# A change to a kernel

A Trainium2 kernel in raw Bass. Each change is traced through the code before it is run; then its result is given, and at the end why.

## The inputs

From the reference program:

~~~python
D_MODEL = 1024
BATCH = 1
SEQ = 1024
DEPTH = 1
N_HEADS_ATTN = 8
N_KV_HEADS = 2
GQA_GROUP = N_HEADS_ATTN // N_KV_HEADS
HEAD_DIM = 64
D_ATTN = N_HEADS_ATTN * HEAD_DIM
D_KV = N_KV_HEADS * HEAD_DIM
N_CONV_GROUPS = 8
D_CONV = D_MODEL - D_ATTN
CONV_WIDTH = 3
CMP_BLOCK = 32
CMP_STRIDE = 16
CMP_HIDDEN = 2 * HEAD_DIM
SEL_BLOCK = 64
SEL_TOPK = 16
WINDOW = 512
Q_CHUNK = 64
D_FF = 2816
FFN_CONV_WIDTH = 3
EPS = 1e-6
NEG = -1e30
BIG = 1e30
PROJ_WIDTHS = [D_ATTN] + [D_KV] * 6 + [3 * N_HEADS_ATTN] + [D_CONV] * 3
W_IN_COLS = sum(PROJ_WIDTHS)
kernel_name = "hymba_nsa_shortconv_convffn"
_drawn_inputs = setup_inputs
def setup_inputs(seed: int = 0) -> dict:
    key = jax.random.key(seed)
    ks = jax.random.split(key, 24)
    nrm = lambda k, shape, s: jax.random.normal(k, shape, jnp.float32) * s
    gain = lambda k, shape: 1.0 + 0.02 * jax.random.normal(k, shape, jnp.float32)
    L = DEPTH
    return {
        "x": nrm(ks[0], (BATCH, SEQ, D_MODEL), 1.0),
        "norm_mix_g": gain(ks[1], (L, D_MODEL)),
        "w_in": nrm(ks[2], (L, D_MODEL, W_IN_COLS), D_MODEL ** -0.5),
        "pos_ck": nrm(ks[3], (L, CMP_BLOCK, HEAD_DIM), 0.1),
        "w_ck1": nrm(ks[4], (L, CMP_BLOCK * HEAD_DIM, CMP_HIDDEN), (CMP_BLOCK * HEAD_DIM) ** -0.5),
        "w_ck2": nrm(ks[5], (L, CMP_HIDDEN, HEAD_DIM), CMP_HIDDEN ** -0.5),
        "pos_cv": nrm(ks[6], (L, CMP_BLOCK, HEAD_DIM), 0.1),
        "w_cv1": nrm(ks[7], (L, CMP_BLOCK * HEAD_DIM, CMP_HIDDEN), (CMP_BLOCK * HEAD_DIM) ** -0.5),
        "w_cv2": nrm(ks[8], (L, CMP_HIDDEN, HEAD_DIM), CMP_HIDDEN ** -0.5),
        "conv_mix_w": nrm(ks[9], (L, CONV_WIDTH, D_CONV), CONV_WIDTH ** -0.5),
        "norm_out_attn_g": gain(ks[10], (L, D_ATTN)),
        "norm_out_conv_g": gain(ks[11], (L, D_CONV)),
        "w_out": nrm(ks[12], (L, D_ATTN + D_CONV, D_MODEL), (D_ATTN + D_CONV) ** -0.5),
        "norm_ffn_g": gain(ks[13], (L, D_MODEL)),
        "w_gate": nrm(ks[14], (L, D_MODEL, D_FF), D_MODEL ** -0.5),
        "w_up": nrm(ks[15], (L, D_MODEL, D_FF), D_MODEL ** -0.5),
        "ffn_conv_w": nrm(ks[16], (L, FFN_CONV_WIDTH, D_FF), FFN_CONV_WIDTH ** -0.5),
        "ffn_conv_b": nrm(ks[17], (L, D_FF), 0.01),
        "w_down": nrm(ks[18], (L, D_FF, D_MODEL), D_FF ** -0.5),
        "norm_final_g": gain(ks[19], (D_MODEL,)),
    }
def setup_inputs(seed=0):
    import zlib
    import numpy as np
    out = dict(_drawn_inputs(seed))
    spreads = {}
    factors = {'pos_ck': 8.0,
     'norm_out_attn_g': 14.555,
     'norm_out_conv_g': 14.884,
     'norm_ffn_g': 4.824,
     'ffn_conv_b': 28.11,
     'norm_final_g': 8.034}
    for name, (base, spread) in spreads.items():
        noise = np.random.default_rng([zlib.crc32(name.encode()), seed]).standard_normal(out[name].shape)
        drawn = base * np.exp(spread * noise) if base else spread * noise
        out[name] = __import__('jax').numpy.asarray(drawn.astype(out[name].dtype))
    for name, factor in factors.items():
        out[name] = (out[name] * factor).astype(out[name].dtype)
    return out
~~~

## The kernel

This version passes the check below. Parts that the changes do not touch are left out, as marked.

~~~python
import numpy as np
import concourse.bass as bass
from concourse import mybir
from contextlib import ExitStack
F32 = mybir.dt.float32
F32R = mybir.dt.float32r
BF16 = mybir.dt.bfloat16
ALU = mybir.AluOpType
ACT = mybir.ActivationFunctionType
AX = mybir.AxisListType
P = 128
D = 1024
T = 1024
KT = D // P
TT = T // P
BANK = 512
HALVES = T // BANK
HEADS, KV, DH = 8, 2, 64
GROUP = HEADS // KV
# ... lines 20 to 22 left out
NCMP = (T - CMP_BLOCK) // CMP_STRIDE + 1
CW = 64
# ... lines 25 to 28 left out
CONV_T = 4
EPS = 1e-6
NEG = -1e30
AR = 10
MR = 6
N_CONV = 3 * CONV_T
N_QKV = HEADS * DH // P + 3 * KV + 1
N_IN = N_CONV + N_QKV
N_OUT = D // P
OUT0 = N_IN
FFN0 = OUT0 + N_OUT
N_UNITS = FFN0 + 3 * FT
RING = 3
P_GMIX, P_GOUT, P_GFFN, P_GFIN = 0, 8, 16, 24
# ... lines 43 to 50 left out
M_ID, M_DIAG, M_EDGE, M_CMP = 0, GROUP * P, (GROUP + 1) * P, (GROUP + 2) * P
NMASK = M_CMP + TT * P
class Steps:
    def __init__(self, eng, sem):
        self.eng, self.sem, self.base, self.local, self.stack = eng, sem, 0, 0, []
    def add(self, ins):
        ins.then_inc(self.sem, 1)
        self.local += 1
    def settle(self):
        self.eng.wait_ge(self.sem, self.base + self.local)
# ... lines 61 to 63 left out
        self.base, self.local = start + per * i, 0
# ... lines 65 to 67 left out
        self.base, self.local = start, per * trips
def key_tiles(i):
    return [(0, j) for j in range(i + 1)] + [(1, j) for j in range(max(0, i - WT), i + 1)] + [(2, 0)]
STEPS = [(i, br, j) for i in range(TT) for br, j in key_tiles(i)]
NS = len(STEPS)
def hybrid_layer(nc, xT, w_units, w_cmp1, w_cmp2, params_d, consts_d, masks_d, alibi_q, alibi_k, outT):
    with ExitStack() as ctx:
        def sb(name, shape, dt=F32):
            return ctx.enter_context(nc.sbuf_tensor(name, shape, dt))
        def sem(name):
            return ctx.enter_context(nc.semaphore(name))
        params = sb("params", [P, NPAR])
        consts = sb("consts", [P, NCON])
        masks = sb("masks", [P, NMASK], BF16)
        w2c = sb("w2c", [P, 2, DH])
        raw = sb("raw", [P, RING, 1024])
        wh = sb("wh", [P, RING, 1024], F32R)
        wl = sb("wl", [P, RING, 1024], F32R)
        F1 = sb("F1", [P, 15, 1024])
# ... lines 87 to 93 stand in the diff
        hidc = sb("hidc", [P, 2, CW])
        posb = sb("posb", [P, 2])
        PS = ctx.enter_context(nc.psum_tensor("PS", [P, 8, BANK], F32))
        def par(c, n=1):
            return params[:, c:c + n] if isinstance(c, int) else params[:, bass.ds(c, n)]
        ident = consts[:, C_ID:C_ID + P]
        ones = consts[:, C_ONE:C_ONE + P]
        def pair(p):
            return PS[:, 2 * p:2 * p + 2, :].rearrange("p a b -> p (a b)")
        Q0, GATE, KV0, Y0, X1 = 0, 4, 5, 11, 5
        U_S, CU_S, CT_S, SQ_S, ACCY = 5, 6, 7, 8, 9
        RF = R1[:, :, :].rearrange("p a b -> p (a b)")
        KCMP, KSEL, KWIN, KEYS = 64, P, P + T, P + 2 * T
# ... lines 107 to 110 left out
        QA = piece(GROUP * T).rearrange("p (i h q) -> p i h q", h=GROUP, q=P)
        QB = piece(GROUP * T).rearrange("p (i h q) -> p i h q", h=GROUP, q=P)
        KA, KB = piece(KEYS), piece(KEYS)
        NV, VW = 2 * TT + 1, DH + 2
        VH = piece(NV * VW).rearrange("p (j d) -> p j d", d=VW)
        VL = piece(NV * VW).rearrange("p (j d) -> p j d", d=VW)
        MH, ML = piece(P), piece(P)
        EB, PTH, PTL = ([buf[:, b // 2, 512 * (b % 2):512 * (b % 2 + 1)] for b in range(4)] for buf in (raw, wh, wl))
        OT = [PBm[:, :, :].rearrange("p a b -> p (a b)")[0:DH + 1, 512 * br:512 * (br + 1)] for br in range(3)]
        RB = PBm[:, :, :].rearrange("p a b -> p (a b)")[:, 0:1024]
# ... lines 121 to 126 stand in the diff
        masks_in = sem("masks_in")
        x_in, aq_in = [sem(f"x_in{k}") for k in range(KT)], sem("aq_in")
        x1_in, out_done = sem("x1_in"), sem("out_done")
        unit_in = [sem(f"unit_in{s}") for s in range(RING)]
        unit_hi, unit_lo, unit_done = sem("unit_hi"), sem("unit_lo"), sem("unit_done")
        dve_step = sem("dve_step")
        sq_ready, acc_ready = sem("sq_ready"), sem("acc_ready")
        ss_ready, ss_read, rt_ready, diag_ready, rb_ready = (sem("ss_ready"), sem("ss_read"), sem("rt_ready"),
                                                             sem("diag_ready"), sem("rb_ready"))
        h_ready, h_hi_ready, h_lo_ready = sem("h_ready"), sem("h_hi_ready"), sem("h_lo_ready")
        v_copied, clear_ready, acc_clear = sem("v_copied"), sem("clear_ready"), sem("acc_clear")
# ... lines 138 to 142 left out
        pos_ready, posb_ready = sem("pos_ready"), sem("posb_ready")
# ... lines 144 to 152 left out
        o_scaled, o_pair, o_ready = sem("o_scaled"), sem("o_pair"), sem("o_ready")
        osq_ready, on_ready, ot_ready, ma_hi, ma_lo = (sem("osq_ready"), sem("on_ready"), sem("ot_ready"),
                                                       sem("ma_hi"), sem("ma_lo"))
# ... lines 156 to 163 left out
        def norm_sums(acc):
            for t in range(TT):
                last = nc.tensor.matmul(PS[:, 6, t:t + 1], acc[:, t * P:(t + 1) * P], ones[:, 0:1],
                                        start=True, stop=True)
            last.then_inc(ss_ready, 1)
        def norm_spread(pe, m):
            pe.wait_ge(diag_ready, m + 1)
            for h in range(HALVES):
                last = nc.tensor.matmul(PS[:, 6 + h, :], ones, RB[:, h * BANK:(h + 1) * BANK],
                                        start=True, stop=True)
            last.then_inc(rb_ready, 1)
        def norm_act(act, m):
            act.wait_ge(ss_read, m + 1 + (m > 1))
            nc.scalar.activation(small[:, 8:16], small[:, 0:8], ACT.Sqrt).then_inc(rt_ready, 1)
        def norm_dve(dve, steps, m, width):
            dve.wait_ge(ss_ready, m + 1)
# ... lines 180 to 183 left out
            nc.vector.tensor_tensor(RB.rearrange("p (t q) -> p t q", t=TT),
                                    ident.rearrange("p (o q) -> p o q", o=1).broadcast_to([P, TT, P]),
                                    small[:, 24:32].rearrange("p (t o) -> p t o", o=1).broadcast_to([P, TT, P]),
                                    ALU.mult).then_inc(diag_ready, 1)
# ... lines 188 to 196 left out
        def load(sp, base, coef, i, k):
            slot, held, n = at(base, coef, i, k)
            sp.wait_ge(unit_lo, n - RING + 1)
            src = w_units[n] if isinstance(n, int) else w_units[bass.ds(n, 1), :, :].rearrange("o p n -> (o p) n")
            sp.dma_start(raw[:, slot, :], src).then_inc(unit_in[slot], 16)
        def split_hi(act, base, coef, i, k, free=False):
            slot, held, n = at(base, coef, i, k)
            act.wait_ge(unit_in[slot], 16 * held)
            if not free and (not isinstance(n, int) or n >= RING):
                act.wait_ge(unit_done, n - RING + 1)
            nc.scalar.activation(wh[:, slot, :], raw[:, slot, :], ACT.Copy).then_inc(unit_hi, 1)
        def split_lo(dve, base, coef, i, k, free=False):
            slot, held, n = at(base, coef, i, k)
            dve.wait_ge(unit_hi, n + 1)
            if not free and (not isinstance(n, int) or n >= RING):
# ... lines 212 to 236 stand in the diff
        CMP_IN_B = [BANK + (P if i >= WT else 0) for i in range(TT)]
        ENDS = [s + 1 for s in range(NS) if s + 1 == NS or STEPS[s + 1][:2] != STEPS[s][:2]]
        STEP_OF_TURN = [ENDS[3 * i + 2] + 2 for i in range(TT)]
        def act_at(par, e, part):
            return R2[:, 4 * par + 2 * e + part, :]
        T1 = [F1[:, 0, :], F1[:, 1, :]]
        SA = [F1[:, 2, :], F1[:, 3, :]]
# ... lines 244 to 248 left out
        def _(sp):
# ... lines 250 to 263 left out
            sp.wait_ge(mc_lo, CONV_T)
# ... lines 265 to 272 left out
            sp.wait_ge(k_hi, 2 * KV)
            sp.wait_ge(k_lo, 4 * KV)
            sp.wait_ge(v_copied, KV)
            sp.wait_ge(ck_ready, 4 * KV)
            sp.wait_ge(hid_ready, 2 * KV)
            for k in range(KT):
                sp.dma_start(F1[:, X1 + k, :], xT[k]).then_inc(x1_in, 16)
            sp.wait_ge(pt_lo, KV * NS)
# ... lines 281 to 283 left out
            with sp.Fori(0, (N_UNITS - 28) // 3) as i:
                for k in range(3):
                    load(sp, 27, 3, i, k)
            load(sp, N_UNITS - 1, 0, 0, 0)
            for k in range(KT):
                sp.wait_ge(out_ready, k + 1)
                sp.dma_start(outT[k], F1[:, X1 + k, :]).then_inc(out_done, 16)
            sp.wait_ge(out_done, 16 * KT)
# ... lines 292 to 302 stand in the diff
            pool.wait_ge(clear_ready, 4)
            nc.gpsimd.memset(f32(VH[:, :, DH:DH + 1]), 1.0).then_inc(clear_ready, 1)
            pool.dma_start(KB[DH:DH + AR + MR, :], alibi_k).then_inc(ak_in, 16)
            with pool.Fori(0, KV) as g:
                pool.dma_start(QB[DH:DH + AR, :, :, :].rearrange("r i h q -> r (i h q)"),
                               alibi_q[bass.ds(g, 1)].rearrange("o r n -> (o r) n")).then_inc(aq_in, 16)
                w = GROUP * DH
                for i in range(TT):
                    pool.wait_ge(o_scaled, TT * g + i + 1)
                    nc.gpsimd.tensor_tensor(OSUM[:, 0:w], OSUM[:, 0:w], OSUM[:, w:2 * w], ALU.add).then_inc(o_pair, 1)
                    pool.wait_ge(o_pair, TT * g + i + 1)
                    nc.gpsimd.tensor_tensor(F1[:, bass.ds(Q0 + 2 * g, 2), i * P:(i + 1) * P],
# ... lines 315 to 321 stand in the diff
                nc.gpsimd.tensor_tensor(h_lo(k), F1[:, k % 2, :], f32(h_hi(k)), ALU.subtract).then_inc(h_lo_ready, 1)
            nc.gpsimd.memset(ACC, 0.0).then_inc(acc_clear, 1)
        @block.scalar
        def _(act):
            for k in range(KT):
                act.wait_ge(x_in[k], 16)
                if k > 2:
                    act.wait_ge(acc_ready, k - 2)
                dst = F1[:, 10, :] if k == 0 else F1[:, 8 + k % 2, :]
# ... lines 331 to 341 stand in the diff
                nc.scalar.activation(F1[:, U_S, :], pair(0), ACT.Copy).then_inc(u_ready, 1)
                split_hi(act, 3, 3, i, 0)
                act.wait_ge(cu_ready, i + 1)
                nc.scalar.activation(F1[:, CT_S, :], F1[:, CU_S, :], ACT.Copy, scale=par(P_CONV + 3 * i + 2))\
                    .then_inc(tap_ready, 1)
                split_hi(act, 4, 3, i, 0)
                act.wait_ge(y_ready, i + 1)
                nc.scalar.activation(F1[:, SQ_S, :], F1[:, bass.ds(Y0 + i, 1), :].rearrange("p o t -> p (o t)"),
                                     ACT.Square).then_inc(ysq_ready, 1)
            def evac(base, coef, i, k, slot):
                _, _, n = at(base, coef, i, k)
                act.wait_ge(unit_done, n + 1)
                nc.scalar.activation(slot, pair(n_pair(base + k)), ACT.Copy).then_inc(qkv_ready, 1)
# ... lines 355 to 358 left out
            split_hi(act, 15, 0, 0, 0)
            evac(13, 0, 0, 0, F1[:, 1, :])
            for k in range(CONV_T):
                act.wait_ge(yn_ready, k + 1)
                nc.scalar.activation(R2[:, k, :], F1[:, Y0 + k, :], ACT.Copy).then_inc(mc_hi, 1)
            with act.Fori(0, 2) as i:
                for k in range(3):
                    split_hi(act, 16, 3, i, k)
                    evac(14, 3, i, k, F1[:, bass.ds(3 * i + k + 2, 1), :].rearrange("p o t -> p (o t)"))
            for n in range(20, 23):
                if n + 2 < 24:
                    split_hi(act, n + 2, 0, 0, 0)
                evac(n, 0, 0, 0, F1[:, n - 12, :])
# ... lines 372 to 381 stand in the diff
                    return F1[half * DH:(half + 1) * DH, bass.ds(KV0 + 3 * g + what, 1), :].rearrange("p o t -> p (o t)")
                def to_compress(dst, half):
                    nc.scalar.activation(dst[0:DH, :], kv_rows(2, half), ACT.Copy).then_inc(ck_ready, 1)
# ... lines 385 to 390 stand in the diff
                    rows = slice((h % 2) * DH, (h % 2 + 1) * DH)
                    src = F1[rows, bass.ds(Q0 + 2 * g + h // 2, 1), :].rearrange("p o (i q) -> p (o i) q", q=P)
                    for dst in (QA[rows, :, h, :], QB[0:DH, :, h, :]):
                        nc.scalar.activation(dst, src, ACT.Copy, scale=DH ** -0.5).then_inc(q_hi, 1)
                to_compress(CK, 0)
                for half in range(2):
                    nc.scalar.activation(KA[half * DH:(half + 1) * DH, KSEL + half * T:KSEL + (half + 1) * T], kv_rows(0, half),
                                         ACT.Copy).then_inc(k_hi, 1)
# ... lines 399 to 401 left out
                for rows in (slice(0, DH), slice(DH, P)):
                    nc.scalar.activation(KA[rows, KCMP:KCMP + NCMP], PS[0:DH, 6, P:P + NCMP], ACT.Copy)\
                        .then_inc(kc_hi, 1)
                for h in range(1, GROUP):
                    queries(h)
                nc.scalar.activation(RB, F1[:, bass.ds(KV0 + 3 * g + 1, 1), :].rearrange("p o t -> p (o t)"), ACT.Copy)\
                    .then_inc(v_copied, 1)
                to_compress(CV, 1)
                act.wait_ge(mt_ready, g + 1)
                nc.scalar.activation(MH[0:96, :], PS[0:96, 0, 0:P], ACT.Copy).then_inc(mt_hi, 1)
                act.wait_ge(vt_ready, g + 1)
                nc.scalar.activation(VH[:, 0:2 * TT, 0:DH].rearrange("p (b j) d -> p b j d", b=2),
                                     pair(2).rearrange("p (j b d) -> p b j d", b=2, d=DH), ACT.Copy).then_inc(v_hi, 1)
# ... lines 415 to 421 stand in the diff
                            act.wait_ge(pv_done, NS * g + s - 3)
                        nc.scalar.activation(PTH[s % 4], PS[:, s % 4, :], ACT.Exp).then_inc(pt_hi, 1)
                        nc.scalar.activation(EB[s % 4], PS[:, s % 4, :], ACT.Exp).then_inc(e_ready, 1)
                    if s - 2 in ENDS and ENDS.index(s - 2) % 3 == 1:
                        n = ENDS.index(s - 2)
                        act.wait_ge(pv_done, NS * g + s - 2)
# ... lines 428 to 443 stand in the diff
                d = n - OUT0
                act.wait_ge(x1_ready, d + 1)
                if not isinstance(d, int) or d:
# ... lines 447 to 453 stand in the diff
                for k in range(3):
                    residual_square(OUT0 + 2, 3, i, k)
            norm_act(act, 2)
            for k in range(KT):
                act.wait_ge(h_ready, KT + k + 1)
                nc.scalar.activation(h_hi(k), F1[:, k % 2, :], ACT.Copy).then_inc(h_hi_ready, 1)
            def gated(base, coef, i, k, e, f, par_pair, down):
                _, _, n = at(base, coef, i, k)
                split_hi(act, base + 2, coef, i, k)
                act.wait_ge(unit_done, n + 1)
                nc.scalar.activation(T1[e], pair(2 * e), ACT.Identity, scale=par(P_FCW + 3 * f + 2), bias=par(P_FCB + f))\
                    .then_inc(g_tap, 1)
                split_hi(act, base + 2, coef, i, k + 1)
# ... lines 467 to 471 left out
                if down is not None:
                    act.wait_ge(unit_done, down)
                nc.scalar.activation(act_at(par_pair, e, 0), SA[e], ACT.Copy).then_inc(a_hi, 1)
# ... lines 475 to 483 left out
            for k in range(KT):
                act.wait_ge(down_added, 10 * KT + k + 1)
                if k > 1:
                    act.wait_ge(acc2_ready, k - 1)
                nc.scalar.activation(SQ[k % 2], F1[:, X1 + k, :], ACT.Square).then_inc(x2sq_ready, 1)
            norm_act(act, 3)
        @block.vector
        def _(dve):
            steps = Steps(dve, dve_step)
            for k in range(1, KT):
                dve.wait_ge(sq_ready, k + 1)
                if k > 1:
                    dve.wait_ge(acc_ready, k - 1)
                nc.vector.tensor_tensor(F1[:, 10, :], F1[:, 10, :], F1[:, 8 + k % 2, :], ALU.add).then_inc(acc_ready, 1)
# ... lines 498 to 508 stand in the diff
                y = F1[:, bass.ds(Y0 + i, 1), :].rearrange("p o t -> p (o t)")
                cu, tap = F1[:, CU_S, :], F1[:, CT_S, :]
                split_lo(dve, 2, 3, i, 0, free=True)
                dve.wait_ge(u_ready, i + 1)
                dve.wait_ge(unit_done, 3 * i + 2)
                nc.vector.tensor_tensor(cu, pair(1), F1[:, U_S, :], ALU.mult).then_inc(cu_ready, 1)
                split_lo(dve, 3, 3, i, 0)
                dve.wait_ge(tap_ready, i + 1)
                dve.wait_ge(cu_ready, i + 1)
                for lag in (1, 2):
                    steps.add(nc.vector.scalar_tensor_tensor(tap[:, lag:], cu[:, 0:T - lag], par(P_CONV + 3 * i + 2 - lag),
                                                             tap[:, lag:], ALU.mult, ALU.add))
                    steps.settle()
                split_lo(dve, 4, 3, i, 0)
                dve.wait_ge(unit_done, 3 * i + 3)
                nc.vector.tensor_tensor(y, pair(2), tap, ALU.mult).then_inc(y_ready, 1)
                dve.wait_ge(ysq_ready, i + 1)
                nc.vector.tensor_tensor(F1[:, ACCY, :], F1[:, ACCY, :], F1[:, SQ_S, :], ALU.add).then_inc(accy_ready, 1)
# ... lines 527 to 531 left out
            for k in range(CONV_T):
                nc.vector.scalar_tensor_tensor(F1[:, Y0 + k, :], F1[:, Y0 + k, :], par(P_GOUT + 4 + k), pair(3),
                                               ALU.mult, ALU.mult).then_inc(yn_ready, 1)
# ... lines 535 to 538 left out
            with dve.Fori(0, 2) as i:
                for k in range(3):
                    split_lo(dve, 16, 3, i, k)
            for n in range(22, 24):
                split_lo(dve, n, 0, 0, 0)
            dve.wait_ge(gexp_ready, 1)
            steps.add(nc.vector.tensor_scalar_add(gates[:, :, :], gates[:, :, :], 1.0))
            steps.settle()
            steps.add(nc.vector.reciprocal(gates[:, :, :], gates[:, :, :]))
            steps.settle()
            for g in range(KV):
                g3 = gates[:, :, (3 * g + 2) * GROUP:(3 * g + 3) * GROUP]
                steps.add(nc.vector.tensor_tensor(g3, g3, consts[:, C_VALID:C_VALID + TT]
# ... lines 552 to 557 stand in the diff
                    rows, other = slice(half * DH, (half + 1) * DH), slice((1 - half) * DH, (2 - half) * DH)
                    cols = slice(KSEL + half * T, KSEL + (half + 1) * T)
                    dve.wait_ge(k_hi, 2 * g + half + 1)
                    nc.vector.tensor_copy(KA[other, cols], f32(KA[rows, cols])).then_inc(k_lo, 1)
                    nc.vector.tensor_tensor(KB[0:DH, cols],
                                            F1[rows, bass.ds(KV0 + 3 * g, 1), :].rearrange("p o t -> p (o t)"),
                                            f32(KA[rows, cols]), ALU.subtract).then_inc(k_lo, 1)
                def queries(h, tiles):
                    e = h % 2
                    rows, other = slice(e * DH, (e + 1) * DH), slice((1 - e) * DH, (2 - e) * DH)
                    dve.wait_ge(q_hi, 2 * GROUP * g + 2 * h + 1)
                    nc.vector.scalar_tensor_tensor(QA[other, tiles, h, :],
                                                   F1[rows, bass.ds(Q0 + 2 * g + h // 2, 1), :]
# ... lines 571 to 577 left out
                nc.vector.tensor_tensor(KB[0:DH, KCMP:KCMP + NCMP], PS[0:DH, 6, P:P + NCMP],
                                        f32(KA[0:DH, KCMP:KCMP + NCMP]), ALU.subtract).then_inc(kc_lo, 1)
# ... lines 580 to 597 left out
                nc.vector.tensor_tensor(ML[0:96, :], PS[0:96, 0, 0:P], f32(MH[0:96, :]), ALU.subtract).then_inc(mt_lo, 1)
                dve.wait_ge(v_hi, g + 1)
                nc.vector.tensor_tensor(VL[:, 0:2 * TT, 0:DH].rearrange("p (b j) d -> p b j d", b=2),
                                        pair(2).rearrange("p (j b d) -> p b j d", b=2, d=DH),
                                        f32(VH[:, 0:2 * TT, 0:DH]).rearrange("p (b j) d -> p b j d", b=2),
                                        ALU.subtract).then_inc(v_lo, 1)
                dve.wait_ge(kc_hi, 3 * g + 3)
                nc.vector.tensor_tensor(VL[KCMP:KCMP + NCMP, 2 * TT, 0:DH], PS[0:NCMP, 7, P:P + DH],
                                        f32(VH[KCMP:KCMP + NCMP, 2 * TT, 0:DH]), ALU.subtract).then_inc(kc_lo, 1)
# ... lines 607 to 615 left out
                def scale(i):
                    steps.settle()
                    if i:
                        dve.wait_ge(o_ready, TT * g + i)
                    nc.vector.tensor_tensor(
                        OSUM.rearrange("p (a n d) -> p a n d", a=2, d=DH), turned[:, :, :, 0:DH],
                        factor.rearrange("p (a n o) -> p a n o", a=2, o=1).broadcast_to([P, 2, 6, DH]), ALU.mult)\
                        .then_inc(o_scaled, 1)
                for s in range(NS + 6):
                    if s < NS:
                        dve.wait_ge(e_ready, NS * g + s + 1)
                        nc.vector.tensor_tensor(PTL[s % 4], EB[s % 4], f32(PTH[s % 4]), ALU.subtract).then_inc(pt_lo, 1)
                    if s - 1 in ENDS and ENDS.index(s - 1) % 3 != 1:
                        n = ENDS.index(s - 1)
                        dve.wait_ge(pv_done, NS * g + s - 1)
                        if n and n % 3 == 0:
                            dve.wait_ge(ot_turned, TT * g + n // 3)
                        nc.vector.tensor_copy(OT[n % 3], PS[0:DH + 1, 4 + n % 2, :]).then_inc(ot_copied, 1)
                    for later, part in ((1, invert), (2, weigh), (3, scale)):
# ... lines 635 to 643 stand in the diff
                o = F1[:, 0:4, t * P:(t + 1) * P]
# ... lines 645 to 651 stand in the diff
            def residual(base, coef, i, k):
                split_lo(dve, base + 2, coef, i, k)
                _, _, n = at(base, coef, i, k)
                d = n - OUT0
                dve.wait_ge(unit_done, n + 1)
                x1 = F1[:, bass.ds(X1 + d, 1), :].rearrange("p o t -> p (o t)")
                nc.vector.tensor_tensor(x1, pair((base + k) % 3), x1, ALU.add).then_inc(x1_ready, 1)
                dve.wait_ge(x1sq_ready, d + 1)
# ... lines 660 to 666 stand in the diff
                for k in range(3):
                    residual(OUT0 + 2, 3, i, k)
            norm_dve(dve, steps, 2, D)
            dve.wait_ge(rb_ready, 3)
            for k in range(KT):
                if k > 1:
                    dve.wait_ge(h_lo_ready, KT + k - 1)
                nc.vector.scalar_tensor_tensor(F1[:, k % 2, :], F1[:, X1 + k, :], par(P_GFFN + k), pair(3),
                                               ALU.mult, ALU.mult).then_inc(h_ready, 1)
            def gated(base, coef, i, k, e, f, par_pair):
                _, _, n = at(base, coef, i, k)
                split_lo(dve, base + 2, coef, i, k)
# ... lines 679 to 683 left out
                nc.vector.scalar_tensor_tensor(T1[e][:, 2:], gate[:, 0:T - 2], par(P_FCW + 3 * f), T1[e][:, 2:],
                                               ALU.mult, ALU.add).then_inc(taps_ready, 1)
                split_lo(dve, base + 2, coef, i, k + 1)
                dve.wait_ge(unit_done, n + 2)
                dve.wait_ge(silu_ready, f + 1)
                nc.vector.tensor_tensor(SA[e], SA[e], pair(2 * e + 1), ALU.mult).then_inc(a_ready, 1)
# ... lines 690 to 692 left out
            def add_down(d, counted, n):
                if d < KT - 1:
                    dve.wait_ge(down_done, counted + d + 1)
                else:
                    dve.wait_ge(unit_done, n)
                x1 = F1[:, X1 + d, :]
                nc.vector.tensor_tensor(x1, pair(DOWN_PAIRS[d]), x1, ALU.add).then_inc(down_added, 1)
# ... lines 700 to 712 left out
            dve.wait_ge(acc_clear, 3)
            for d in range(KT + 1):
                if d < KT:
                    add_down(d, (KT - 1) * 10, N_UNITS)
                if d:
# ... lines 718 to 720 left out
                    nc.vector.tensor_tensor(ACC, ACC, SQ[(d - 1) % 2], ALU.add).then_inc(acc2_ready, 1)
            norm_dve(dve, steps, 3, D)
            dve.wait_ge(rb_ready, 4)
            for k in range(KT):
                nc.vector.scalar_tensor_tensor(F1[:, X1 + k, :], F1[:, X1 + k, :], par(P_GFIN + k), pair(3),
                                               ALU.mult, ALU.mult).then_inc(out_ready, 1)
        @block.tensor
        def _(pe):
            pe.wait_ge(consts_in, 32)
# ... lines 730 to 738 stand in the diff
            unit_matmuls(pe, 12, 0, 0, 0, 0, h_hi, h_lo)
            pe.wait_ge(accy_ready, CONV_T)
            norm_sums(F1[:, ACCY, :])
            pe.wait_ge(cu_ready, CONV_T)
            unit_matmuls(pe, 13, 0, 0, 0, 1, h_hi, h_lo)
            norm_spread(pe, 1)
            pe.wait_ge(y_ready, CONV_T)
            with pe.Fori(0, 3) as i:
                for k in range(3):
                    unit_matmuls(pe, 14, 3, i, k, (14 + k) % 3, h_hi, h_lo)
            pe.wait_ge(qkv_ready, N_QKV)
            for t in range(TT):
                last = nc.tensor.transpose(PS[:, 4 + t // 4, (t % 4) * P:(t % 4 + 1) * P], F1[:, GATE, t * P:(t + 1) * P],
                                           ident)
            last.then_inc(gt_ready, 1)
# ... lines 754 to 756 left out
            pe.wait_ge(mc_lo, CONV_T)
            for kv in range(2):
                for l in range(CMP_BLOCK // 2):
                    c = (P_POSK, P_POSV)[kv] + l
                    last = nc.tensor.matmul(PS[:, 6, kv:kv + 1], W1C[:, kv, l, :], params[:, c:c + 1], start=l == 0,
                                            stop=l == CMP_BLOCK // 2 - 1)
            last.then_inc(pos_ready, 1)
            pe.wait_ge(gexp_ready, 1)
            pe.wait_ge(posb_ready, 1)
            pe.wait_ge(ak_in, 16)
            pe.wait_ge(clear_ready, 5)
            with pe.Fori(0, KV) as g:
                def compressed_hidden(kv, src):
                    pe.wait_ge(ck_ready, 4 * g + 2 * kv + 2)
                    for l in range(CMP_BLOCK // 2):
                        last = nc.tensor.matmul(PS[:, 6 + kv, 0:NCMP], W1C[:, kv, l, :],
                                                src[:, 2 * l:2 * l + CMP_STRIDE * (NCMP - 1) + 1:CMP_STRIDE],
                                                start=l == 0, stop=l == CMP_BLOCK // 2 - 1)
                    last.then_inc(hid_ready, 1)
# ... lines 776 to 793 left out
                for b in range(NR):
# ... lines 795 to 797 left out
                    if i == 0:
                        pe.wait_ge(q_hi, 2 * GROUP * g + 2 * h + 2)
                        pe.wait_ge(q_lo, 2 * GROUP * g + 2 * h + 2)
# ... lines 801 to 817 left out
                    last = mask(bank + 2, b_diag, M_DIAG, P)
                    if not lead:
                        scores(bank + 3, CMP_IN_B[i] - BANK, h, i, KCMP, CW, True)
                        last = mask(bank + 2, CMP_IN_B[i], cmp_mask, CW)
                    last.then_inc(sb_ready, 1)
# ... lines 823 to 827 left out
                for t in range(TT):
                    last = nc.tensor.transpose(PS[:, 4 + t // 4, (t % 4) * P:(t % 4 + 1) * P], RB[:, t * P:(t + 1) * P],
                                               ident)
                last.then_inc(vt_ready, 1)
# ... lines 832 to 836 left out
                def key_scores(s):
                    i, br, j = STEPS[s]
                    if s > 3:
                        pe.wait_ge(e_ready, NS * g + s - 3)
                    out, key = PS[:, s % 4, :], (KSEL, KWIN, 0)[br] + j * P
                    cols = slice(key, key + P)
# ... lines 843 to 847 left out
                    last = nc.tensor.matmul(out, KB[0:DH + AR + MR, cols], flat(QB[0:DH + AR + MR, i, :, :]),
                                            start=False, stop=mask is None)
                    if mask is not None:
                        last = nc.tensor.matmul(out, masks[:, mask:mask + P], masks[:, M_ID:M_ID + GROUP * P],
                                                start=False, stop=True)
                    last.then_inc(st_ready, 1)
                def values(s):
                    i, br, j = STEPS[s]
                    pe.wait_ge(pt_lo, NS * g + s + 1)
                    first, end = s == 0 or STEPS[s - 1][:2] != (i, br), s + 1 in ENDS
# ... lines 858 to 866 left out
                    nc.tensor.matmul(out, VH[:, n, 0:DH + 1], PTL[s % 4], start=False, stop=end).then_inc(pv_done, 1)
                def turn(i):
                    pe.wait_ge(ot_copied, 2 * (TT * g + i + 1))
                    pe.wait_ge(win_copied, TT * g + i + 1)
                    if i:
                        pe.wait_ge(o_scaled, TT * g + i)
                    for n in range(3 * GROUP):
                        last = nc.tensor.transpose(PS[:, 6 + n // 6, (n % 6) * VW:(n % 6) * VW + DH + 1],
                                                   OT[n // GROUP][:, (n % GROUP) * P:(n % GROUP + 1) * P],
                                                   ident[0:DH + 1, 0:DH + 1])
                    last.then_inc(ot_turned, 1)
                key_scores(0)
                key_scores(1)
                key_scores(2)
                pe.wait_ge(v_lo, g + 1)
                pe.wait_ge(kc_lo, 2 * g + 2)
                for s in range(NS + 3):
                    if s + 3 < NS:
                        key_scores(s + 3)
                    if s < NS:
# ... lines 887 to 913 stand in the diff
                for d in range(KT):
                    p = DOWN_PAIRS[d]
                    if d in (0, 4):
                        pe.wait_ge(a_ready, pairs_read[d // 4])
                    if d in (2, 3, 6, 7):
                        pe.wait_ge(down_added, before + d - 1)
                    for a in range(2):
                        w_h, w_l = (w[:, units[a][0], d * P:(d + 1) * P] for w in (wh, wl))
                        for h in range(HALVES):
                            out, cols = PS[:, 2 * p + h, :], slice(h * BANK, (h + 1) * BANK)
                            nc.tensor.matmul(out, w_h, act_at(par_pair, a, 0)[:, cols], start=a == 0, stop=False)
                            nc.tensor.matmul(out, w_h, act_at(par_pair, a, 1)[:, cols], start=False, stop=False)
                        for h in range(HALVES):
                            out, cols = PS[:, 2 * p + h, :], slice(h * BANK, (h + 1) * BANK)
                            last = nc.tensor.matmul(out, w_l, act_at(par_pair, a, 0)[:, cols], start=False, stop=a == 1)
                        if d == KT - 1:
                            last.then_inc(unit_done, 1)
                    if d < KT - 1:
                        last.then_inc(down_done, 1)
# ... lines 933 to 944 left out
            pe.wait_ge(acc2_ready, KT)
# ... lines 946 to 963 left out
def _shape_constants():
# ... lines 965 to 971 left out
    m[:, M_ID:M_ID + GROUP * P] = np.tile(np.eye(P), (1, GROUP))
# ... lines 973 to 994 left out
    for br, cols in enumerate((slice(P, P + T), slice(P + T, P + 2 * T), slice(0, P))):
        ak[[AR + br, AR + 3 + br], cols] = 1.0
    return consts, m, aq, ak
def kernel(x, norm_mix_g, w_in, pos_ck, w_ck1, w_ck2, pos_cv, w_cv1, w_cv2, conv_mix_w, norm_out_attn_g,
# ... lines 999 to 1012 left out
    cols = lambda a, n: np.asarray(a).reshape(n, P).T
# ... lines 1014 to 1017 left out
    first = lambda a: np.asarray(a)[0].reshape(16, P, P).transpose(1, 0, 2).reshape(P, 2, 1024)
# ... lines 1019 to 1032 left out
~~~

## The check

Each version is built for the chip and then run in the instruction-level simulator with its race detector on. The run must end, and the outputs must be finite and agree with the reference within bounds. A version can fail by a data race, a semaphore race, a deadlock, NaN or inf, wrong values, a read of memory that it has not written, or a refusal by the build. The simulator fills memory that was never written with NaN and refuses most reads of bytes that still belong to an earlier tile.

## Change 1, to the kernel above

~~~diff
--- before.py
+++ after.py
@@ -87,7 +87,8 @@
         R1 = sb("R1", [P, 16, 1024], F32R)
         R2 = sb("R2", [P, 8, 1024], F32R)
         PBm = sb("PBm", [P, 2, 768])
-        small = sb("small", [P, 64])
+        small = sb("small", [P, 56])
+        head_ss = sb("head_ss", [P, KV * TT])
         gates = sb("gates", [P, TT, 3 * HEADS])
         nmax = sb("nmax", [P, 3, TT, GROUP])
         coef = sb("coef", [P, 2, 3 * GROUP])
@@ -121,6 +122,7 @@
         CK, CV = raw[:, 1, :], raw[:, 2, :]
         W1C = F1[:, Y0:Y0 + 4, :].rearrange("p a b -> p (a b)").rearrange("p (k l h) -> p k l h", k=2, l=16)
         OSUM = F1[:, GATE, 0:3 * GROUP * DH]
+        SQ_HEADS = F1[:, GATE, 3 * GROUP * DH:].rearrange("p (a b) -> p a b", a=2)
         def f32(ap):
             return ap.bitcast(F32)
         consts_in, late_in, w1_in, ak_in = sem("consts_in"), sem("late_in"), sem("w1_in"), sem("ak_in")
@@ -212,25 +214,35 @@
                 dve.wait_ge(unit_done, n - RING + 1)
             nc.vector.tensor_tensor(wl[:, slot, :], raw[:, slot, :], f32(wh[:, slot, :]), ALU.subtract)\
                 .then_inc(unit_lo, 1)
-        def unit_matmuls(pe, base, coef, i, k, p, hi, lo, order=range(KT), arrives=None):
+        def unit_tile(slot, p, hi, lo, kt, first, end):
+            w_h, w_l = wh[:, slot, kt * P:(kt + 1) * P], wl[:, slot, kt * P:(kt + 1) * P]
+            for h in range(HALVES):
+                out, cols = PS[:, 2 * p + h, :], slice(h * BANK, (h + 1) * BANK)
+                nc.tensor.matmul(out, w_h, hi(kt)[:, cols], start=first, stop=False)
+                nc.tensor.matmul(out, w_h, lo(kt)[:, cols], start=False, stop=False)
+            for h in range(HALVES):
+                out, cols = PS[:, 2 * p + h, :], slice(h * BANK, (h + 1) * BANK)
+                last = nc.tensor.matmul(out, w_l, hi(kt)[:, cols], start=False, stop=end)
+            return last
+        def unit_matmuls(pe, base, coef, i, k, p, hi, lo, order=range(KT), part=None):
             slot, held, n = at(base, coef, i, k)
             pe.wait_ge(unit_lo, n + 1)
-            for kt in order:
-                if arrives:
-                    arrives(kt)
-                w_h, w_l = wh[:, slot, kt * P:(kt + 1) * P], wl[:, slot, kt * P:(kt + 1) * P]
-                first, end = kt == order[0], kt == order[-1]
-                for h in range(HALVES):
-                    out, cols = PS[:, 2 * p + h, :], slice(h * BANK, (h + 1) * BANK)
-                    nc.tensor.matmul(out, w_h, hi(kt)[:, cols], start=first, stop=False)
-                    nc.tensor.matmul(out, w_h, lo(kt)[:, cols], start=False, stop=False)
-                for h in range(HALVES):
-                    out, cols = PS[:, 2 * p + h, :], slice(h * BANK, (h + 1) * BANK)
-                    last = nc.tensor.matmul(out, w_l, hi(kt)[:, cols], start=False, stop=end)
-            last.then_inc(unit_done, 1)
+            for kt in part or order:
+                last = unit_tile(slot, p, hi, lo, kt, kt == order[0], kt == order[-1])
+            if kt == order[-1]:
+                last.then_inc(unit_done, 1)
+        def two_units(pe, n, h_count):
+            pe.wait_ge(unit_lo, n + 2)
+            for kt in range(KT):
+                pe.wait_ge(h_lo_ready, h_count + kt + 1)
+                for a in range(2):
+                    last = unit_tile((n + a) % RING, a, h_hi, h_lo, kt, kt == 0, kt == KT - 1)
+                    if kt == KT - 1:
+                        last.then_inc(unit_done, 1)
         h_hi, h_lo = (lambda k: R1[:, k, :]), (lambda k: R1[:, 8 + k, :])
         m_hi = lambda k: R1[:, k, :] if k < 4 else R2[:, k - 4, :]
         m_lo = lambda k: R1[:, 4 + k, :] if k < 4 else R2[:, k, :]
+        OT_PAIRS = [(OUT0 + 2) % 3, 3] * 2
         ROWS = [(h, i) for h in range(GROUP) for i in range(TT)]
         NR = len(ROWS)
         CMP_FIRST = [(i + 1) % 4 != 0 for i in range(TT)]
@@ -292,11 +304,11 @@
         @block.gpsimd
         def _(pool):
             pool.dma_start(masks[:, :], masks_d).then_inc(masks_in, 16)
+            pool.wait_ge(ss_ready, 1)
+            nc.gpsimd.memset(F1[:, ACCY, :], 0.0).then_inc(acc_clear, 1)
             for k in range(KT):
                 pool.wait_ge(h_hi_ready, k + 1)
                 nc.gpsimd.tensor_tensor(h_lo(k), F1[:, k, :], f32(h_hi(k)), ALU.subtract).then_inc(h_lo_ready, 1)
-            pool.wait_ge(ss_ready, 1)
-            nc.gpsimd.memset(F1[:, ACCY, :], 0.0).then_inc(acc_clear, 1)
             pool.wait_ge(unit_done, N_IN)
             for pad, value in ((KA[:, 0:P], 0.0), (KB[0:DH, 0:P], 0.0), (VH, 0.0), (VL, 0.0)):
                 nc.gpsimd.memset(f32(pad), value).then_inc(clear_ready, 1)
@@ -315,7 +327,7 @@
                                             OSUM[:, 0:w].rearrange("p (a b) -> p a b", a=2),
                                             OSUM[:, 2 * w:3 * w].rearrange("p (a b) -> p a b", a=2), ALU.add)\
                         .then_inc(o_ready, 1)
-            pool.wait_ge(o_ready, KV * TT)
+            pool.wait_ge(osq_ready, KV * TT)
             nc.gpsimd.memset(ACC, 0.0).then_inc(acc_clear, 1)
             for k in range(KT):
                 pool.wait_ge(h_hi_ready, KT + k + 1)
@@ -331,11 +343,10 @@
                 nc.scalar.activation(dst, F1[:, k, :], ACT.Square).then_inc(sq_ready, 1)
             norm_act(act, 0)
             split_hi(act, 0, 0, 0, 0)
+            split_hi(act, 1, 0, 0, 0)
             for k in range(KT):
                 act.wait_ge(h_ready, k + 1)
                 nc.scalar.activation(h_hi(k), F1[:, k, :], ACT.Copy).then_inc(h_hi_ready, 1)
-            split_hi(act, 1, 0, 0, 0)
-            act.wait_ge(h_lo_ready, KT)
             with act.Fori(0, CONV_T) as i:
                 split_hi(act, 2, 3, i, 0, free=True)
                 act.wait_ge(unit_done, 3 * i + 1)
@@ -372,10 +383,7 @@
             act.wait_ge(gt_ready, 1)
             nc.scalar.activation(gates[:, :, :], PS[:, 4:6, :].rearrange("p a (b c) -> p (a b) c", c=P)[:, :, 0:3 * HEADS],
                                  ACT.Exp, scale=-1.0).then_inc(gexp_ready, 1)
-            act.wait_ge(pos_ready, 1)
-            nc.scalar.activation(posb[:, :], PS[:, 6, 0:2], ACT.Copy).then_inc(posb_ready, 1)
             act.wait_ge(clear_ready, 5)
-            act.wait_ge(posb_ready, 1)
             act.wait_ge(unit_lo, N_IN + 1)
             with act.Fori(0, KV) as g:
                 def kv_rows(what, half):
@@ -385,6 +393,7 @@
                     nc.scalar.activation(dst[DH:P, 0:T - 1], kv_rows(2, half)[:, 1:T], ACT.Copy).then_inc(ck_ready, 1)
                 def hidden(kv):
                     act.wait_ge(hid_ready, 2 * g + kv + 1)
+                    act.wait_ge(posb_ready, 1)
                     nc.scalar.activation(hidc[:, kv, 0:NCMP], PS[:, 6 + kv, 0:NCMP], ACT.Gelu_apprx_tanh,
                                          bias=posb[:, kv:kv + 1]).then_inc(gelu_ready, 1)
                 def queries(h):
@@ -415,7 +424,7 @@
                 hidden(1)
                 act.wait_ge(kvc_ready, 2 * g + 2)
                 nc.scalar.activation(VH[KCMP:KCMP + NCMP, 2 * TT, 0:DH], PS[0:NCMP, 7, P:P + DH], ACT.Copy).then_inc(kc_hi, 1)
-                for s in range(NS + 3):
+                for s in range(NS + 8):
                     if s < NS:
                         act.wait_ge(st_ready, NS * g + s + 1)
                         if s > 3:
@@ -428,16 +437,18 @@
                         if n > 1:
                             act.wait_ge(ot_turned, TT * g + n // 3)
                         nc.scalar.activation(OT[1], PS[0:DH + 1, 4 + n % 2, :], ACT.Copy).then_inc(win_copied, 1)
+                    if s - 5 in STEP_OF_TURN:
+                        i = STEP_OF_TURN.index(s - 5)
+                        act.wait_ge(o_ready, TT * g + i + 1)
+                        nc.scalar.activation(SQ_HEADS, F1[:, bass.ds(Q0 + 2 * g, 2), i * P:(i + 1) * P], ACT.Square,
+                                             accum_out=head_ss[:, bass.ds(TT * g + i, 1)]).then_inc(osq_ready, 1)
                 act.wait_ge(pv_done, NS * g + NS)
-            act.wait_ge(o_ready, KV * TT)
-            for t in range(TT):
-                nc.scalar.activation(PS[:, t, :].rearrange("p (a b) -> p a b", a=4), F1[:, 0:4, t * P:(t + 1) * P],
-                                     ACT.Square, accum_out=small[:, 56 + t:57 + t]).then_inc(osq_ready, 1)
+            split_hi(act, 24, 0, 0, 0, free=True)
             act.wait_ge(ss_read, 3)
             nc.scalar.activation(small[:, 8:16], small[:, 0:8], ACT.Sqrt).then_inc(rt_ready, 1)
             for k in range(4):
                 act.wait_ge(ot_ready, k + 1)
-                nc.scalar.activation(m_hi(k), pair(k), ACT.Copy, scale=par(P_GOUT + k)).then_inc(ma_hi, 1)
+                nc.scalar.activation(m_hi(k), pair(OT_PAIRS[k]), ACT.Copy, scale=par(P_GOUT + k)).then_inc(ma_hi, 1)
             def residual_square(base, coef, i, k):
                 split_hi(act, base + 2, coef, i, k)
                 _, _, n = at(base, coef, i, k)
@@ -447,7 +458,6 @@
                     act.wait_ge(acc1_ready, d)
                 nc.scalar.activation(SQ[0], F1[:, bass.ds(X1 + d, 1), :].rearrange("p o t -> p (o t)"), ACT.Square)\
                     .then_inc(x1sq_ready, 1)
-            split_hi(act, 24, 0, 0, 0)
             residual_square(OUT0, 0, 0, 0)
             residual_square(OUT0 + 1, 0, 0, 0)
             with act.Fori(0, 2) as i:
@@ -498,11 +508,11 @@
             dve.wait_ge(consts_in, 32)
             norm_dve(dve, steps, 0, D)
             split_lo(dve, 0, 0, 0, 0)
+            split_lo(dve, 1, 0, 0, 0)
             dve.wait_ge(rb_ready, 1)
             for k in range(KT):
                 nc.vector.scalar_tensor_tensor(F1[:, k, :], F1[:, k, :], par(P_GMIX + k), pair(3), ALU.mult, ALU.mult)\
                     .then_inc(h_ready, 1)
-            split_lo(dve, 1, 0, 0, 0)
             dve.wait_ge(acc_clear, 1)
             with dve.Fori(0, CONV_T) as i:
                 steps.enter(i, CONV_T, 2)
@@ -552,6 +562,8 @@
                                                   .rearrange("p (t o) -> p t o", o=1).broadcast_to([P, TT, GROUP]),
                                                   ALU.mult))
             steps.settle()
+            dve.wait_ge(pos_ready, 1)
+            nc.vector.tensor_copy(posb[:, :], PS[:, 6, 0:2]).then_inc(posb_ready, 1)
             with dve.Fori(0, KV) as g:
                 steps.enter(g, KV, 2 * TT)
                 for half in range(2):
@@ -635,9 +647,12 @@
                         if s - later in STEP_OF_TURN:
                             part(STEP_OF_TURN.index(s - later))
                 steps.leave()
-            dve.wait_ge(osq_ready, TT)
-            nc.vector.tensor_scalar(small[:, 0:8], small[:, 56:64], 1.0 / (HEADS * DH), EPS, ALU.mult, ALU.add)\
+            dve.wait_ge(osq_ready, KV * TT)
+            steps.add(nc.vector.tensor_tensor(small[:, 0:8], head_ss[:, 0:TT], head_ss[:, TT:2 * TT], ALU.add))
+            steps.settle()
+            nc.vector.tensor_scalar(small[:, 0:8], small[:, 0:8], 1.0 / (HEADS * DH), EPS, ALU.mult, ALU.add)\
                 .then_inc(ss_read, 1)
+            split_lo(dve, 24, 0, 0, 0, free=True)
             dve.wait_ge(rt_ready, 3)
             newton(steps)
             for t in range(TT):
@@ -645,7 +660,7 @@
                 nc.vector.tensor_scalar(o, o, small[:, 24 + t:25 + t], None, ALU.mult).then_inc(on_ready, 1)
             for k in range(4):
                 dve.wait_ge(ma_hi, k + 1)
-                nc.vector.scalar_tensor_tensor(m_lo(k), pair(k), par(P_GOUT + k), f32(m_hi(k)), ALU.mult, ALU.subtract)\
+                nc.vector.scalar_tensor_tensor(m_lo(k), pair(OT_PAIRS[k]), par(P_GOUT + k), f32(m_hi(k)), ALU.mult, ALU.subtract)\
                     .then_inc(ma_lo, 1)
             dve.wait_ge(x1_in, 16 * KT)
             dve.wait_ge(acc_clear, 2)
@@ -660,7 +675,6 @@
                 if not isinstance(d, int) or d:
                     dve.wait_ge(acc1_ready, d)
                 nc.vector.tensor_tensor(ACC, ACC, SQ[0], ALU.add).then_inc(acc1_ready, 1)
-            split_lo(dve, 24, 0, 0, 0)
             residual(OUT0, 0, 0, 0)
             residual(OUT0 + 1, 0, 0, 0)
             with dve.Fori(0, 2) as i:
@@ -730,9 +744,10 @@
             pe.wait_ge(acc_ready, KT - 1)
             norm_sums(F1[:, 10, :])
             norm_spread(pe, 0)
-            arrives = lambda kt: pe.wait_ge(h_lo_ready, kt + 1)
-            with pe.Fori(0, CONV_T) as i:
-                unit_matmuls(pe, 0, 3, i, 0, 0, h_hi, h_lo, arrives=arrives)
+            two_units(pe, 0, 0)
+            unit_matmuls(pe, 2, 0, 0, 0, 2, h_hi, h_lo)
+            with pe.Fori(1, CONV_T) as i:
+                unit_matmuls(pe, 0, 3, i, 0, 0, h_hi, h_lo)
                 unit_matmuls(pe, 1, 3, i, 0, 1, h_hi, h_lo)
                 unit_matmuls(pe, 2, 3, i, 0, 2, h_hi, h_lo)
             pe.wait_ge(u_ready, CONV_T)
@@ -887,27 +902,32 @@
                         values(s)
                     if s in STEP_OF_TURN:
                         turn(STEP_OF_TURN.index(s))
-                pe.wait_ge(o_ready, TT * g + TT)
+                pe.wait_ge(o_scaled, TT * g + TT)
+            order = [4, 5, 6, 7, 0, 1, 2, 3]
+            for n in (OUT0, OUT0 + 1):
+                unit_matmuls(pe, n, 0, 0, 0, n % 3, m_hi, m_lo, order, order[:4])
+            pe.wait_ge(on_ready, TT)
             for k in range(4):
-                pe.wait_ge(on_ready, TT)
+                if k > 1:
+                    pe.wait_ge(ma_lo, k - 1)
                 for t in range(TT):
-                    last = nc.tensor.transpose(PS[:, 2 * k + t // 4, (t % 4) * P:(t % 4 + 1) * P],
+                    last = nc.tensor.transpose(PS[:, 2 * OT_PAIRS[k] + t // 4, (t % 4) * P:(t % 4 + 1) * P],
                                                F1[:, k, t * P:(t + 1) * P], ident)
                 last.then_inc(ot_ready, 1)
-            order = [4, 5, 6, 7, 0, 1, 2, 3]
-            pe.wait_ge(ma_lo, 4)
-            unit_matmuls(pe, OUT0, 0, 0, 0, OUT0 % 3, m_hi, m_lo, order)
-            unit_matmuls(pe, OUT0 + 1, 0, 0, 0, (OUT0 + 1) % 3, m_hi, m_lo, order)
+            for kt in order[4:]:
+                pe.wait_ge(ma_lo, kt + 1)
+                for n in (OUT0, OUT0 + 1):
+                    unit_matmuls(pe, n, 0, 0, 0, n % 3, m_hi, m_lo, order, [kt])
             with pe.Fori(0, 2) as i:
                 for k in range(3):
                     unit_matmuls(pe, OUT0 + 2, 3, i, k, (OUT0 + 2 + k) % 3, m_hi, m_lo, order)
             pe.wait_ge(acc1_ready, N_OUT)
             norm_sums(ACC)
             norm_spread(pe, 2)
-            arrives = lambda kt: pe.wait_ge(h_lo_ready, KT + kt + 1)
             pe.wait_ge(x1_ready, N_OUT)
-            for k in range(4):
-                unit_matmuls(pe, FFN0, 0, 0, k, k, h_hi, h_lo, arrives=arrives if k == 0 else None)
+            two_units(pe, FFN0, KT)
+            for k in (2, 3):
+                unit_matmuls(pe, FFN0, 0, 0, k, k, h_hi, h_lo)
             def down(base, coef, i, k, par_pair, pairs_read, counted, before):
                 units = [at(base, coef, i, k + a) for a in range(2)]
                 pe.wait_ge(unit_lo, units[1][2] + 1)
~~~

### Trace

1. Hunks in order.
- `small` shrinks from 64 to 56 columns, and `head_ss` [P,16] is new.
- `SQ_HEADS` is F1 slot 4, columns 768:1024, as [P,2,128].
- `unit_matmuls` is split into `unit_tile`, takes `part`, and loses `arrives`. `two_units` and `OT_PAIRS` are new; (23+2)%3 = 1 gives [1,3,1,3].
- Pool: the ACCY memset moves ahead of the h_lo loop, and the ACC memset waits on `osq_ready` 16.
- ACT: split 1 moves earlier, `h_lo_ready` KT is dropped, posb leaves, `hidden` waits `posb_ready`, and squares run inside the attention loop (NS+8). Split 24 moves up with free=True, and pairs come from `OT_PAIRS`.
- DVE: splits 1 and 24 move, it takes over the posb copy, and it sums the two `head_ss` halves.
- PE: `two_units` at 0 and 31, `Fori(1, CONV_T)`, `o_scaled` replaces `o_ready`, and the output units run in parts.

2. Space. The big buffers total 61440 + 65536 + 32768 + 36864 + 6144 = 202752 bytes. masks takes 3584, w2c 512, small 256, gates 768, nmax 384, coef 96, hidc 512, posb 8, making 208872. params and consts have widths partly left out; the visible uses suggest about 1.7 KB, near 210.6 KB against about 212,800. Growth is 56·4 + 16·4 − 256 = 32 bytes. The exact sum cannot be formed, but the visible margin is far above 32. Printed uses of `small` stay below column 32; old columns 56:64 have no user left.

3. Start-up order. ACT runs norm_act(0), split 0, split 1, then waits h_ready. DVE runs norm_dve(0), split_lo 0 (unit_hi 1), split_lo 1 (unit_hi 2), then rb_ready 1. PE gives rb_ready in `norm_spread(pe, 0)` before `two_units` asks unit_lo 2. Loads 0 to 2 need no unit_lo count. No cycle.

4. Does moving the ACCY memset collide? Slot 9 held squares for odd k. ss_ready 1 follows PE's `pe.wait_ge(acc_ready, KT - 1)`, so DVE has read slot 9. h_lo reads slots 0..7 only.

5. What did ACT's dropped `h_lo_ready, KT` protect? Pool reads F1 slot 5 for h_lo while ACT writes U_S = 5. ACT first waits unit_done 3i+1 = 1. In `two_units` that increment comes at kt=7, after `pe.wait_ge(h_lo_ready, h_count + kt + 1)` = 8. The order survives through PE.

6. `two_units(pe, 0, 0)`: slots 0,1; banks 0-1 and 2-3. The two groups interleave in different banks, so a start in one clears no bits of the other. At kt=7, a=0 gives unit_done 1 and a=1 gives 2; matmuls complete in program order. Unit 2 then goes to pair 2. `Fori(1, 4)` gives n = 3,4,5 up to 9,10,11 with slots 0,1,2. Reuse of pair 0 by unit 3 needs unit_lo 4; that split_hi follows the U copy on ACT. Pair 1 needs unit_lo 5, after the cu product; pair 2 needs unit_lo 6, after y.

7. posb. DVE waits pos_ready 1, reads bank 6 (one PSUM input, fp32) and increments posb_ready. PE waits posb_ready 1 before any g work writes bank 6, and ACT waits it in `hidden`. PE's pos matmuls wait mc_lo and nothing DVE does later among printed lines; lines 754-756 are left out.

8. The squares: can ACT deadlock? ENDS[0..2] = 1,2,3, so STEP_OF_TURN[0] = 5 and ACT waits o_ready 1 at s=10, having already issued e_ready 11. DVE scales at s=8, needing e_ready 9; PE turns at s=5. Middle: i=1 has five steps, ENDS[5]=8, turn at 10, DVE scale at 13, ACT at 15 with e_ready 16 already given. Last: ENDS[23]=NS, turn NS+2, ACT at NS+7, inside range(NS + 8). All eight run, so osq_ready ends at 16. Shapes [P,2,128] match on both sides, and accum is one column at 8g+i.

9. PE no longer waits o_ready between groups. `scale(0)` has no o_ready wait, since `if i:` skips it; could g=1 overwrite OSUM while Pool reads it for g=0, i=7? ACT waits o_ready 8 at s=NS+7 of g=0 before any g=1 work. DVE's g=1 work depends on ACT increments (k_hi, e_ready) issued later. So OSUM is ordered, now through ACT.
- The turned banks 6,7 are guarded by o_scaled 8.
- OT against RB: ACT writes RB after that same wait, which follows the turn.

10. Statistics. Head columns t and 8+t cover 256 features each, 512 in all, matching 1/(HEADS·DH). The DVE add is settled before the in-place tensor_scalar. DVE rescales F1 0:4 only after osq_ready 16, hence after the ACT reads and Pool writes. Pool's ACC memset waits 16 too, so even if ACC (definition left out) covers slot 4 it follows the squares. ss_read remains the third increment.

11. Split 24, free=True. n=24, slot 0: raw holds EB 0,1, wh PTH 0,1, wl PTL 0,1. ACT waited `pv_done, NS * g + NS`, so PE is finished with PTH and PTL; DVE follows by unit_hi 25. The skipped unit_done 22 was met by the earlier evac of unit 22. SP reloads raw only after pt_lo KV·NS. Lines 281-283 are left out, so no extra SP wait can be excluded; the load rule asks only unit_lo 22.

12. Output units. PE reaches unit 23, pair 2 (banks 4,5), after turn(7), which waited ot_copied and win_copied. Unit 24 uses pair 0; its exp readers precede pt_lo KV·NS. First halves use kt 4..7, i.e. R2, complete since mc_lo. Visible attention pieces total 4096·2 + 2176·2 + 1122·2 + 256 = 15044 columns and fit R1, so R2 is intact. unit_lo 25 needs split_lo 24, issued before DVE waits rt_ready 3: no cycle with on_ready.

13. Transposes. k=0 to pair 1, k=1 to pair 3, k=2 after ma_lo 1, k=3 after ma_lo 2; each ma_lo follows ma_hi, so both readers are done. Pairs 2 and 0 keep partial sums untouched. For kt=0..3, PE waits ma_lo kt+1; starts occur only at kt=4, and unit_done increments at kt=3, 23 before 24. Unit 25 overwrites pair 1 after ma_lo 4. Unit 26, pair 2, needs unit_lo 27, issued after residual(OUT0) read it.

14. `two_units(pe, 31, 8)` needs unit_lo 33. The last residual is n=30 and splits 32, before norm 2, so the count is there. x1_ready 8 frees pairs 0,1. T1 overwrites F1 slot 0 only after unit_done 32, which follows h_lo_ready 16. Unit 34 in pair 3 follows the rb reads for the same reason.

15. Weighing: no fault appears in the printed lines. The riskiest access is `scale(0)` of g=1 on OSUM after PE's o_ready wait left; it is closed by `act.wait_ge(o_ready, TT * g + i + 1)` reached at s = NS+7. Residual risk lies in left-out SP lines and helper definitions. The forecast is a pass.

Verdict before the run: it passes the check (chance of passing: 88 in 100).

### Result

The version passed the check.

## Why change 1 passed

A near version failed with a data race:

~~~text
RaceCondition: Single-core race (core 0)
WRITE(F1) without proper synchronization with prior op READ(F1) which is Pool instruction #38, but this WRITE is only synchronized with Pool instructions through #37.
Prior Instruction I-367 :  PL TensorTensor out=[dt.float32@F1_set:R[Pool_tmp_372][[15360, 128], [1024, 2], [1, 128]]] in=[dt.float32@F1_set+4096:[[15360, 128], [1, 256]], dt.float32@F1_set+4608:[[15360, 128], [1, 256]]] op=AluOpType.add  update:S[o_ready]++1
[cut]
~~~

From that version to this one:

~~~diff
--- before.py
+++ after.py
@@ -425,5 +425,5 @@
                 act.wait_ge(kvc_ready, 2 * g + 2)
                 nc.scalar.activation(VH[KCMP:KCMP + NCMP, 2 * TT, 0:DH], PS[0:NCMP, 7, P:P + DH], ACT.Copy).then_inc(kc_hi, 1)
-                for s in range(NS + 7):
+                for s in range(NS + 8):
                     if s < NS:
                         act.wait_ge(st_ready, NS * g + s + 1)
~~~

The weakest place is the seam between the two head groups. The change turns PE's `pe.wait_ge(o_ready, TT * g + TT)` into a wait on `o_scaled`, which says nothing about Pool's last add. `scale(0)` skips its own wait through `if i:`. So only ACT keeps group 1's `scale(0)` from overwriting `OSUM` while Pool still reads it.

The last turn is at NS+2, so `if s - 5 in STEP_OF_TURN` matches it at s = NS+7. `range(NS + 8)` includes that trip. ACT there waits `o_ready` 8 before any group 1 work, and DVE's group 1 work waits on later ACT increments.

`range(NS + 7)` ends at NS+6 and drops the last wait and square. The message names a Pool add reading F1 from element 4096 and 4608, which are `OSUM[:, 0:w]` and `OSUM[:, 2 * w:3 * w]`, with the `o_ready` increment. The unordered F1 write is likely group 1's `scale(0)`; the message does not name it. Before the change, PE's `o_ready` wait protected this. `osq_ready` would also have stopped at 14 against waits for 16, a hang no run shows. The deciding rule comes from the code and the message: each rewrite of a buffer must be ordered after its last reader, directly or through another engine.

On a chip. No chip run of this version is shown, and a pass in the simulator leaves that open.

The trace in hindsight. The forecast was right. Step 8 decided it by running the last turn to NS+7 "inside range(NS + 8)", and step 9 named the `OSUM` seam, which the near version's message supports. Recounted, 7 squares per group would give 14, and 8 give 16. Steps 11 and 12 leaned in part on left-out SP lines and buffer helpers, and step 2 on unseen widths of `params` and `consts`. The pass settles for the build and simulator that space suffices and that no unseen wait blocks.

To carry over. When a wait on a buffer's last reader is replaced by a wait on its writer at a loop seam, find which engine still waits for that reader and check that its delayed, shifted step runs on the last trip.
